# A change to a kernel

A Trainium2 kernel in raw Bass. Each change is traced through the code before it is run; then its result is given, and at the end why.

## The inputs

From the reference program:

~~~python
D_MODEL = 2048
BATCH = 1
SEQ = 256
DEPTH = 2
HEAD_DIM = 128
A_HEADS = 8
A_WIDTH = A_HEADS * HEAD_DIM
DILATED_BRANCHES = ((128, 1), (512, 4), (2048, 16))
A_QBLOCK = 128
B_WIDTH = D_MODEL - A_WIDTH
B_GROUP = 16
B_GROUPS = B_WIDTH // B_GROUP
B_STATE = 64
DT_MIN = 1e-3
DT_MAX = 1e-1
C_HEADS = D_MODEL // HEAD_DIM
C_WIDTH = C_HEADS * HEAD_DIM
GRID_W = 64
NA_ROWS_MAX = 8
NA_COLS = 16
T5_BUCKETS = 32
T5_MAX_DISTANCE = 1024
D_FF = 4 * D_MODEL
RMS_EPS = 1e-6
NEG_INF = -1e30
N_EVEN = (DEPTH + 1) // 2
N_ODD = DEPTH // 2
kernel_name = "hybrid_dilated_s5_neighbourhood_encoder"
_drawn_inputs = setup_inputs
def setup_inputs(seed: int = 0) -> dict:
    key = jax.random.key(seed)
    ks = jax.random.split(key, 22)
    f32 = jnp.float32
    nrm = lambda k, shape, sc: (jax.random.normal(k, shape, f32) * sc)
    lam_im_init = jnp.pi * jnp.arange(B_STATE, dtype=f32)
    return {
        "x": nrm(ks[0], (BATCH, SEQ, D_MODEL), 1.0),
        "t5_bias": nrm(ks[1], (T5_BUCKETS, A_HEADS), 0.5),
        "ab_w_in": nrm(ks[2], (N_EVEN, D_MODEL, 3 * A_WIDTH + B_WIDTH), D_MODEL ** -0.5),
        "ab_w_out": nrm(ks[3], (N_EVEN, A_WIDTH + B_WIDTH, D_MODEL), (A_WIDTH + B_WIDTH) ** -0.5),
        "s5_lam_re": -0.5 + nrm(ks[4], (N_EVEN, 2, B_GROUPS, B_STATE), 0.01),
        "s5_lam_im": lam_im_init + nrm(ks[5], (N_EVEN, 2, B_GROUPS, B_STATE), 0.01),
        "s5_log_step": jax.random.uniform(ks[6], (N_EVEN, 2, B_GROUPS), f32,
                                          minval=math.log(DT_MIN), maxval=math.log(DT_MAX)),
        "s5_b_re": nrm(ks[7], (N_EVEN, B_GROUPS, B_STATE, B_GROUP), (2 * B_GROUP) ** -0.5),
        "s5_b_im": nrm(ks[8], (N_EVEN, B_GROUPS, B_STATE, B_GROUP), (2 * B_GROUP) ** -0.5),
        "s5_c_re": nrm(ks[9], (N_EVEN, 2, B_GROUPS, B_GROUP, B_STATE), (2 * B_STATE) ** -0.5),
        "s5_c_im": nrm(ks[10], (N_EVEN, 2, B_GROUPS, B_GROUP, B_STATE), (2 * B_STATE) ** -0.5),
        "s5_d": nrm(ks[11], (N_EVEN, B_WIDTH), 1.0),
        "s5_w_glu": nrm(ks[12], (N_EVEN, B_WIDTH, B_WIDTH), B_WIDTH ** -0.5),
        "c_w_qkv": nrm(ks[13], (N_ODD, D_MODEL, 3 * C_WIDTH), D_MODEL ** -0.5),
        "c_w_out": nrm(ks[14], (N_ODD, C_WIDTH, D_MODEL), C_WIDTH ** -0.5),
        "c_rpb": nrm(ks[15], (N_ODD, C_HEADS, 2 * NA_ROWS_MAX - 1, 2 * NA_COLS - 1), 0.5),
        "norm_mix": 1.0 + nrm(ks[16], (DEPTH, D_MODEL), 0.02),
        "norm_mlp": 1.0 + nrm(ks[17], (DEPTH, D_MODEL), 0.02),
        "mlp_w1": nrm(ks[18], (DEPTH, D_MODEL, D_FF), D_MODEL ** -0.5),
        "mlp_w2": nrm(ks[19], (DEPTH, D_FF, D_MODEL), D_FF ** -0.5),
        "norm_final": 1.0 + nrm(ks[20], (D_MODEL,), 0.02),
    }
def setup_inputs(seed=0):
    import zlib
    import numpy as np
    out = dict(_drawn_inputs(seed))
    spreads = {}
    factors = {'s5_lam_re': 8.0,
     's5_b_re': 3.516,
     's5_b_im': 3.508,
     's5_c_re': 3.501,
     's5_c_im': 3.49,
     'norm_mix': 6.109,
     'norm_final': 2.842}
    for name, (base, spread) in spreads.items():
        noise = np.random.default_rng([zlib.crc32(name.encode()), seed]).standard_normal(out[name].shape)
        drawn = base * np.exp(spread * noise) if base else spread * noise
        out[name] = __import__('jax').numpy.asarray(drawn.astype(out[name].dtype))
    for name, factor in factors.items():
        out[name] = (out[name] * factor).astype(out[name].dtype)
    return out
~~~

## The kernel

This version passes the check below. Parts that the changes do not touch are left out, as marked.

~~~python
from contextlib import ExitStack
import numpy as np
import concourse.bass as bass
from concourse import mybir
F32 = mybir.dt.float32
F32R = mybir.dt.float32r
ALU = mybir.AluOpType
ACT = mybir.ActivationFunctionType
AX_X = mybir.AxisListType.X
P = 128
D = 2048
T = 256
KT = D // P
HD = 128
HA = 8
HC = 16
FF = 4 * D
QUARTER = FF // 4
CH = 16
NST = 64
NG = 64
NPAIR = NG // 2
PT = 4
NT = NPAIR // PT
GRID_W = 64
ROWS = T // GRID_W
RPB_ROWS, RPB_COLS = 15, 31
RPB_PAD = 127
EPS = 1e-6
NEG = -1e30
SCALE = 1.0 / float(np.sqrt(HD))
BLK = 256
SUBK = 4
RAWK = 8
TB = 16
MAGIC = 12582912.0
TWO_PI = 2.0 * np.pi
# ... lines 38 to 40 left out
GELU_A = 0.044715
GELU_B = float(np.sqrt(2.0 / np.pi))
J_U = 0
J_Q, J_K, J_V = 4, 8, 12
J_GLU = 16
# ... lines 46 to 50 left out
J_END = J_MLP1 + 64
def gelu_tile(q):
    t = (q - 5) // PT
    return t if q >= 5 and (q - 5) % PT == 0 and t < NT else None
def tile0(j):
    return 2 * j + 2 * min(max(j - J_GLU, 0), 2)
X_BEFORE = [0, 16, 80, 96, 160]
# ... lines 58 to 63 left out
SMALL_STEPS = 42
def at_head(o, h, part):
    return o[:, h, part, :] if isinstance(h, int) else o[:, bass.ds(h, 1), part, :].rearrange("p o t -> p (o t)")
def build(nc, ins, out):
    ctx = ExitStack()
    KB = 1024
    arena = (nc.sbuf_base + 31) // 32 * 32
    def at(name, shape, off, dt=F32):
        return nc.alloc_sbuf_tensor_at(name, shape, dt, offset=arena + int(off))
    with ctx:
        def sem(name):
            return ctx.enter_context(nc.semaphore(name))
        raw = at("raw", [P, 4, RAWK, BLK], 0)
        whl = at("whl", [P, 4, SUBK, 2, BLK], 32 * KB, F32R)
        x = at("x", [P, KT, T], 64 * KB)
        act = at("act", [P, KT, 2, T], 80 * KB, F32R)
        half = at("half", [P, 2, T], 112 * KB)
        ysum = at("ysum", [P, 2, T], 114 * KB)
        ident = at("ident", [P, P], 116 * KB)
        ones = at("ones", [P, P], 116.5 * KB)
        gcol = at("gcol", [P, 88], 117 * KB)
        small = at("small", [P, 64], 117.5 * KB)
        eps_c = small[:, 0:1]
        lstep = small[:, 1:2]
        stat = small[:, 8:32].rearrange("p (a k q) -> p a k q", a=2, k=6)
        U0 = 118 * KB
        qk_a = at("qk_a", [P, 2, HA, T], U0)
        v_a = at("v_a", [P, 2, HA * HD], U0 + 16 * KB)
# ... lines 92 to 107 left out
        v_s = at("v_s", [P, 3, 2, T], U0 + 64 * KB, F32R)
        cnat = at("cnat", [P, 2, 2, NT, 2, NST], U0)
        rows = at("rows", [P, 16, 2 * NST], U0 + 16 * KB)
        t5sb = at("t5sb", [HA, 512], U0 + 24 * KB)
        t5tab = at("t5tab", [32, HA], U0 + 26 * KB)
        onehot = at("onehot", [32, 512], U0 + 27 * KB)
        grow = at("grow", [88, P], U0 + 29 * KB)
        xin = at("xin", [P, 2, D], U0 + 40 * KB)
        bnat = at("bnat", [P, 2, NPAIR, 2 * CH], U0 + 56 * KB)
        zt = at("zt", [P, 2, 3, NPAIR, 2], U0 + 72.75 * KB)
        ctmp = at("ctmp", [P, 2, 2, P], U0 + 74.25 * KB)
        rpbw = at("rpbw", [HC, 7, RPB_PAD], U0 + 76.75 * KB)
# ... lines 120 to 134 left out
        psum = ctx.enter_context(nc.psum_tensor("psum", [P, 8, 512], F32))
        t5_dram = nc.dram_tensor("t5_rel", [P, HA, 512], F32).ap()
        rpb_dram = nc.dram_tensor("rpb_pad", [GRID_W, HC, 7 * RPB_PAD], F32).ap()
        raw_in = [sem(f"raw_in{s}") for s in range(4)]
        x_in = sem("x_in")
        small_in = sem("small_in")
        rows_in = sem("rows_in")
        b_in, c_in = sem("b_in"), sem("c_in")
        b_zero = sem("b_zero")
        ones_set = sem("ones_set")
        rpb_zero, rpb_in, rpb_out = sem("rpb_zero"), sem("rpb_in"), sem("rpb_out")
        t5_out = sem("t5_out")
# ... lines 147 to 151 left out
        x_tr = sem("x_tr")
        x_ready = sem("x_ready")
        g_tr, g_ready = sem("g_tr"), sem("g_ready")
        t5_mm, t5_ev = sem("t5_mm"), sem("t5_ev")
        sq_done, ssum_done = sem("sq_done"), sem("ssum_done")
        norm_mm, norm_std, norm_rstd = sem("norm_mm"), sem("norm_std"), sem("norm_rstd")
        nrm_done = sem("nrm_done")
        act_hi, act_ready = sem("act_hi"), sem("act_ready")
        resid_sum = sem("resid_sum")
        relu_sum, relu_sq, hid_hi, hid_ready = sem("relu_sum"), sem("relu_sq"), sem("hid_hi"), sem("hid_ready")
        step_v = sem("step_v")
        step_a = sem("step_a")
        par_tr, par_ready = sem("par_tr"), sem("par_ready")
        b_tr, bt_ready = sem("b_tr"), sem("bt_ready")
# ... lines 166 to 189 left out
        AW = HA * HD
        STREAM = [
# ... lines 192 to 206 left out
        def _(sp):
            def load_bias_c(h, b):
                for r in range(ROWS):
# ... lines 210 to 212 left out
                    dst = bias_c[GRID_W * (r % 2):GRID_W * (r % 2 + 1), b, r // 2, :]
                    sp.dma_start(dst.rearrange("p (r c) -> p r c", r=ROWS), src).then_inc(bias_in[b], 16)
            for tt in range(2):
                sp.dma_start(xin[:, tt, :], ins["x"][0, tt * P:(tt + 1) * P, :]).then_inc(x_in, 16)
            for j0, n, w in STREAM:
                wk = w.rearrange("(k p) n -> p k n", p=P)
                if j0 == 0:
                    for r in range(2 * n):
                        if r >= 4:
                            sp.wait_ge(lo_done, 2 * r - 6)
                        src = wk[:, RAWK * (r % 2):RAWK * (r % 2 + 1), r // 2 * BLK:(r // 2 + 1) * BLK]
                        sp.dma_start(raw[:, r % 4], src).then_inc(raw_in[r % 4], 16)
                    continue
                if j0 == J_QKV1:
                    sp.wait_ge(rpb_out, 16)
                if j0 == J_QKV1:
                    with sp.Fori(0, n // 6) as i:
# ... lines 230 to 255 left out
        def _(pool):
            pchain = [0]
            def link(instruction):
                pchain[0] += 1
                instruction.then_inc(pool_step, 1)
                pool.wait_ge(pool_step, pchain[0])
# ... lines 262 to 265 left out
            def norm_squares(n):
                for kt in range(KT):
                    pool.wait_ge(x_ready, X_BEFORE[n] + kt + 1)
                    if kt == 0:
                        nc.gpsimd.tensor_tensor(ssum[:], x[:, 0], x[:, 0], ALU.mult).then_inc(ssum_done, 1)
                        continue
                    pool.wait_ge(ssum_done, KT * n + kt)
                    nc.gpsimd.tensor_tensor(sq[:], x[:, kt], x[:, kt], ALU.mult).then_inc(sq_done, 1)
                    pool.wait_ge(sq_done, (KT - 1) * n + kt)
                    nc.gpsimd.tensor_tensor(ssum[:], ssum[:], sq[:], ALU.add).then_inc(ssum_done, 1)
            def norm_low(n):
                for kt in range(KT):
                    pool.wait_ge(act_hi, KT * n + kt + 1)
                    nc.gpsimd.tensor_tensor(act[:, kt, 1, :], nrm[:, kt % 4, :], act[:, kt, 0, :].bitcast(F32),
                                            ALU.subtract).then_inc(act_ready, 1)
            norm_squares(0)
            norm_low(0)
            pool.wait_ge(par_ready, 2)
            pool.wait_ge(bt_ready, 4)
            def rot(t, i):
                return t[:, i].rearrange("p d g b -> p (d g) b")
            def angle_add(t, dst, a, b, n, into=None):
                ca, sa = rot(t, 0)[:, :, a:a + n], rot(t, 1)[:, :, a:a + n]
                cb = rot(t, 0)[:, :, b:b + 1].to_broadcast([P, 2 * NPAIR, n])
                sb_ = rot(t, 1)[:, :, b:b + 1].to_broadcast([P, 2 * NPAIR, n])
                tmp = p2[:].rearrange("p s a t -> p (s a t)")[:, 0:2 * NPAIR * n].rearrange("p (g b) -> p g b", b=n)
                co, so = into or (rot(t, 0)[:, :, dst:dst + n], rot(t, 1)[:, :, dst:dst + n])
                link(nc.gpsimd.tensor_tensor(co, ca, cb, ALU.mult))
                link(nc.gpsimd.tensor_tensor(tmp, sa, sb_, ALU.mult))
                link(nc.gpsimd.tensor_tensor(co, co, tmp, ALU.subtract))
                link(nc.gpsimd.tensor_tensor(so, sa, cb, ALU.mult))
                link(nc.gpsimd.tensor_tensor(tmp, ca, sb_, ALU.mult))
                link(nc.gpsimd.tensor_tensor(so, so, tmp, ALU.add))
# ... lines 299 to 314 left out
                angle_add(tab1, n + 1, 1, n, count)
            angle_add(tab1, None, 4, 4, 1, into=[par[:, 1 + k].rearrange("p d g -> p (d g)").unsqueeze(2) for k in range(2)])
            pool.wait_ge(rpb_out, 16)
            pool.wait_ge(f_ready, 4 * NT)
            HT = T // 2
            def table_low(m):
                if m >= 2 * NPAIR:
# ... lines 322 to 361 left out
            norm_squares(4)
        @block.scalar
        def _(a):
            a.dma_start(ident[:], ins["c_ident"]).then_inc(small_in, 16)
            a.dma_start(onehot[:], ins["c_onehot"]).then_inc(small_in, 16)
            a.dma_start(t5tab[:], ins["t5_bias"]).then_inc(small_in, 16)
            a.dma_start(grow[0:32, :], ins["norm_mix"].rearrange("l (k p) -> (l k) p", p=P)).then_inc(small_in, 16)
            a.dma_start(grow[32:64, :], ins["norm_mlp"].rearrange("l (k p) -> (l k) p", p=P)).then_inc(small_in, 16)
            a.dma_start(grow[64:80, :], ins["norm_final"].rearrange("(k p) -> k p", p=P)).then_inc(small_in, 16)
            a.dma_start(grow[80:88, :], ins["s5_d"][0].rearrange("(k p) -> k p", p=P)).then_inc(small_in, 16)
            for twice in range(2):
                cols = slice(NST * twice, NST * (twice + 1))
                a.dma_start(rows[:, 0, cols], ins["s5_lam_re"][0].rearrange("d g s -> (d g) s")).then_inc(rows_in, 16)
                a.dma_start(rows[:, 1, cols], ins["s5_lam_im"][0].rearrange("d g s -> (d g) s")).then_inc(rows_in, 16)
            a.dma_start(lstep, ins["s5_log_step"].rearrange("a d (g o) -> (a d g) o", o=1)).then_inc(rows_in, 16)
            a.wait_ge(b_zero, 1)
            for i, name in enumerate(("s5_b_re", "s5_b_im")):
                src = ins[name][0].rearrange("(r g) s c -> g s r c", g=2)
                for g in range(2):
                    a.dma_start(bnat[g * NST:(g + 1) * NST, i, :, g * CH:(g + 1) * CH], src[g]).then_inc(b_in, 16)
            a.wait_ge(rpb_zero, 1)
            a.dma_start(rpbw[:, :, 48:48 + RPB_COLS], ins["c_rpb"][0, :, 4:11, :]).then_inc(rpb_in, 16)
            for d in range(2):
                for i, name in enumerate(("s5_c_re", "s5_c_im")):
                    src = ins[name][0, d].rearrange("(t g) c s -> (g c) t s", g=8)
                    for twice in range(2):
                        a.dma_start(cnat[:, d, i, :, twice, :], src).then_inc(c_in, 16)
            a.wait_ge(rpb_in, 16)
            a.dma_start(rpb_dram.rearrange("r h n -> h r n"), rpbw[:].rearrange("h r n -> h (r n)").unsqueeze(1)
                        .to_broadcast([HC, GRID_W, 7 * RPB_PAD])).then_inc(rpb_out, 16)
            def raw_uses(i, j0, jb):
                return i * 16 + 16 * ((j0 + jb) // 2 + 1)
            def high(i, j0, jb, s):
                jp = (j0 + jb) % 2
                piece = 2 * jp + s // 2
                if s % 2 == 0:
                    a.wait_ge(raw_in[piece], raw_uses(i, j0, jb))
                if not (isinstance(i, int) and j0 + 2 * i + jb == 0):
                    a.wait_ge(subs_used, i * 8 + (4 * (j0 + jb) + s - 3))
                nc.scalar.activation(whl[:, s, :, 0, :], raw[:, piece, SUBK * (s % 2):SUBK * (s % 2 + 1), :],
                                     ACT.Copy).then_inc(hi_done, 1)
            def take_halves(i, j0, jb, glu_group=None):
                banks = 2 * ((j0 + jb) % 2 if glu_group is None else glu_group)
                done = 4 * (j0 + jb) + (4 if glu_group is None else 2 * glu_group + 2)
                t = tile0(j0 + jb) + (0 if glu_group is None else 2 * glu_group)
                a.wait_ge(subs_used, i * 8 + done)
                for n in range(2):
                    if t + n >= 2:
                        a.wait_ge(tiles_out, i * 4 + (t + n - 1))
                    nc.scalar.activation(half[:, n], psum[:, banks + n, T:2 * T], ACT.Copy).then_inc(half_done, 1)
            def block_step(i, j0, jb, last=False):
                high(i, j0, jb, 3)
                if not last:
                    for s in range(3):
                        high(i, j0, jb + 1, s)
                take_halves(i, j0, jb)
            def norm(n, base):
                a.wait_ge(norm_mm, n + 1)
                nc.scalar.activation(rstd[:], psum[:, 7, 0:T], ACT.Sqrt, bias=eps_c, scale=1.0 / D).then_inc(norm_std, 1)
                if n == 4:
                    return
                for kt in range(KT):
                    a.wait_ge(nrm_done, KT * n + kt + 1)
                    nc.scalar.activation(act[:, kt, 0, :], nrm[:, kt % 4, :], ACT.Copy).then_inc(act_hi, 1)
            def loop_blocks(j0, n, first=False, last=False):
                with a.Fori(1 if first else 0, n // 2 - (1 if last else 0)) as i:
                    block_step(i, j0, 0)
                    block_step(i, j0, 1)
                if last:
                    block_step(n // 2 - 1, j0, 0)
                    block_step(n // 2 - 1, j0, 1, last=True)
            a.wait_ge(rows_in, 16 * 5)
            nc.scalar.activation(lstep, lstep, ACT.Exp).then_inc(step_a, 1)
            a.wait_ge(step_v, 1)
            a.wait_ge(step_a, 1)
            nc.scalar.activation(rows[:, 3], rows[:, 0], ACT.Exp, scale=lstep).then_inc(step_a, 1)
            a.wait_ge(t5_mm, 1)
            nc.scalar.activation(t5sb[:], psum[0:HA, 1, :], ACT.Copy).then_inc(t5_ev, 1)
            a.wait_ge(t5_ev, 1)
            a.dma_start(t5_dram.rearrange("r h n -> h r n"),
                        t5sb[:].unsqueeze(1).to_broadcast([HA, P, 512])).then_inc(t5_out, 16)
            for s in range(3):
                high(0, 0, 0, s)
            a.wait_ge(ones_set, 2)
            norm(0, 0)
            block_step(0, 0, 0)
            for g in range(4):
                a.wait_ge(b_tr, g + 1)
                nc.scalar.activation(bt[:, 2 * g:2 * g + 2].rearrange("p t i s -> p (t i s)"), psum[:, 6 + g % 2, :],
                                     ACT.Copy).then_inc(bt_ready, 1)
            for j in range(1, 4):
                block_step(0, j, 0)
# ... lines 454 to 558 left out
            for f in range(NT):
                a.wait_ge(glu_out, f + 1)
                nc.scalar.activation(act[:, NT + f, 0, :], u[:, f], ACT.Copy, scale=0.25).then_inc(ob_hi, 1)
            loop_blocks(J_OUT0, 8)
            norm(1, 0)
            for k in range(8):
                loop_blocks(J_MLP0 + 8 * k, 8)
            norm(2, 0)
            a.dma_start(neg_c[:], ins["c_neg_c"]).then_inc(mask_in, 16)
            def outs_high_c(turn, pair):
                for b in range(2):
                    h = turn * 4 + (2 * pair + b)
                    out_high(h + HA, b, at_head(o_c, h, 0))
# ... lines 572 to 598 left out
            take_halves(0, J_OUT1, 0)
            block_step(0, J_OUT1, 1)
            loop_blocks(J_OUT1, 8, first=True)
            norm(3, 0)
            for k in range(8):
                loop_blocks(J_MLP1 + 8 * k, 8, last=(k == 7))
            norm(4, 0)
            for g in range(8):
                a.wait_ge(fin_tr, g + 1)
                nc.scalar.activation(outs[:, g], psum[:, g % 4, :], ACT.Copy).then_inc(fin_ev, 1)
        @block.vector
        def _(v):
            vchain = [0]
            def link(instruction):
                vchain[0] += 1
                instruction.then_inc(step_v, 1)
                v.wait_ge(step_v, vchain[0])
            def ts(dst, src, c0, c1, op0=ALU.mult, op1=ALU.add):
                return nc.vector.tensor_scalar(dst, src, c0, c1, op0, op1)
            def tt(dst, s0, s1, op):
                return nc.vector.tensor_tensor(dst, s0, s1, op)
            def stt(dst, s0, c, s1, op0, op1):
                return nc.vector.scalar_tensor_tensor(out=dst, in0=s0, scalar=c, in1=s1, op0=op0, op1=op1)
            R = [rows[:, k] for k in range(16)]
# ... lines 623 to 628 left out
            link(stt(R[5], R[4], -C1, R[2], ALU.mult, ALU.add))
            link(stt(R[5], R[4], -C2, R[5], ALU.mult, ALU.add))
            link(stt(R[5], R[4], -C3, R[5], ALU.mult, ALU.add))
            link(nc.vector.tensor_scalar(R[5], R[5], 0.25, None, ALU.mult))
            link(tt(R[6], R[5], R[5], ALU.mult))
            link(nc.vector.tensor_scalar(R[7], R[6], 1.0 / 362880, None, ALU.mult))
            for c in (-1.0 / 5040, 1.0 / 120, -1.0 / 6):
                link(stt(R[7], R[7], c, R[6], ALU.add, ALU.mult))
            link(stt(R[7], R[7], 1.0, R[5], ALU.add, ALU.mult))
            link(nc.vector.tensor_scalar(R[8], R[6], -1.0 / 3628800, None, ALU.mult))
            for c in (1.0 / 40320, -1.0 / 720, 1.0 / 24, -0.5):
                link(stt(R[8], R[8], c, R[6], ALU.add, ALU.mult))
            link(nc.vector.tensor_scalar(R[8], R[8], 1.0, None, ALU.add))
            for s_, c_, s2, c2 in ((7, 8, 11, 8), (11, 8, 13, 14)):
                link(stt(R[s2], R[s_], 2.0, R[c_], ALU.mult, ALU.mult))
                link(stt(R[12], R[s_], -2.0, R[s_], ALU.mult, ALU.mult))
                link(nc.vector.tensor_scalar(R[c2], R[12], 1.0, None, ALU.add))
            v.wait_ge(step_a, 2)
            link(tt(R[9], R[3], R[14], ALU.mult))
            link(nc.vector.tensor_scalar(R[9], R[9], 1.0, None, ALU.subtract))
            link(tt(R[10], R[3], R[13], ALU.mult))
            link(tt(R[12], R[0], R[0], ALU.mult))
            link(tt(R[11], R[1], R[1], ALU.mult))
            link(tt(R[12], R[12], R[11], ALU.add))
            link(nc.vector.reciprocal(R[12], R[12]))
            link(tt(R[5], R[9], R[0], ALU.mult))
            link(tt(R[6], R[10], R[1], ALU.mult))
            link(tt(R[5], R[5], R[6], ALU.add))
            link(tt(R[5], R[5], R[12], ALU.mult))
            link(tt(R[6], R[10], R[0], ALU.mult))
            link(tt(R[7], R[9], R[1], ALU.mult))
            link(tt(R[6], R[6], R[7], ALU.subtract))
            link(tt(R[6], R[6], R[12], ALU.mult))
            link(nc.vector.memset(zt[:], 0.0))
            assert vchain[0] == SMALL_STEPS, vchain[0]
            for g in range(KT // 2):
                v.wait_ge(x_tr, g + 1)
                nc.vector.tensor_copy(x[:, 2 * g:2 * g + 2].rearrange("p k t -> p (k t)"),
                                      psum[:, 4 + g % 4, :]).then_inc(x_ready, 2)
            v.wait_ge(g_tr, 1)
            nc.vector.tensor_copy(gcol[:], psum[:, 0, 0:88]).then_inc(g_ready, 1)
            def low(i, j0, jb, s):
                jp = (j0 + jb) % 2
                piece = 2 * jp + s // 2
                v.wait_ge(hi_done, i * 8 + (4 * (j0 + jb) + s + 1))
                tt(whl[:, s, :, 1, :], raw[:, piece, SUBK * (s % 2):SUBK * (s % 2 + 1), :],
                   whl[:, s, :, 0, :].bitcast(F32), ALU.subtract).then_inc(lo_done, 1)
# ... lines 676 to 681 left out
            def store(dst_of):
                def evac(i, j0, jb):
                    for n in range(2):
                        tile_sum(i, j0, jb, n, dst_of(i, j0, jb, n))
                return evac
# ... lines 687 to 716 left out
            def block_step(i, j0, jb, evac, last=False):
                low(i, j0, jb, 3)
                if not last:
                    for s in range(3):
                        low(i, j0, jb + 1, s)
                evac(i, j0, jb)
            def loop_blocks(j0, n, evac, first=False, last=False):
                if first:
                    block_step(0, j0, 0, evac)
                    block_step(0, j0, 1, evac)
                with v.Fori(1 if first else 0, n // 2 - (1 if last else 0)) as i:
                    block_step(i, j0, 0, evac)
                    block_step(i, j0, 1, evac)
                if last:
                    block_step(n // 2 - 1, j0, 0, evac)
                    block_step(n // 2 - 1, j0, 1, evac, last=True)
            def norm(n, gains):
                v.wait_ge(norm_std, n + 1)
                nc.vector.reciprocal(rstd[:], rstd[:]).then_inc(norm_rstd, 1)
                v.wait_ge(norm_rstd, n + 1)
                for kt in range(KT):
                    if n == 4:
                        dst = xfin[:, kt]
                    else:
                        dst = nrm[:, kt % 4]
                        if kt >= 4:
                            v.wait_ge(act_ready, KT * n + kt - 3)
                    stt(dst, x[:, kt], gcol[:, gains + kt:gains + kt + 1], rstd[:], ALU.mult, ALU.mult) \
                        .then_inc(nrm_done, 1)
            for s in range(3):
                low(0, 0, 0, s)
            v.wait_ge(g_ready, 1)
            norm(0, 0)
            v.wait_ge(t5_out, 16)
            u_store = store(lambda i, j0, jb, n: u[:, 2 * (j0 + jb - J_U) + n])
            block_step(0, 0, 0, u_store)
            v.wait_ge(par_tr, 1)
# ... lines 754 to 758 left out
            for g in range(2):
# ... lines 760 to 762 left out
                for k, src, sign in ((0, zr, 1.0), (1, zi, -1.0), (2, zr, -1.0)):
                    nc.vector.tensor_scalar(zt[s_, :, k, :, g], src, sign, None, ALU.mult).then_inc(par_ready, 1)
            block_step(0, 1, 0, u_store)
            block_step(0, 2, 0, u_store)
            v.wait_ge(par_ready, 8)
            v.wait_ge(x_tr, 8)
            for c in range(2 * NT):
                d, t = c // NT, c % NT
# ... lines 771 to 1000 left out
            norm(4, 64)
        @block.tensor
        def _(pe):
            pe.wait_ge(small_in, 16 * 7)
            pe.transpose(psum[:, 0, 0:88], grow[:, :], ident[0:88, 0:88]).then_inc(g_tr, 1)
            pe.matmul(psum[0:HA, 1, :], t5tab[:], onehot[:], start=True, stop=True).then_inc(t5_mm, 1)
            pe.wait_ge(x_in, 32)
            for g in range(KT // 2):
                if g >= 4:
                    pe.wait_ge(x_ready, 2 * (g - 3))
                for k in range(2):
                    for tt_ in range(2):
                        kt = 2 * g + k
                        last = pe.transpose(psum[:, 4 + g % 4, k * T + tt_ * P:k * T + (tt_ + 1) * P],
                                            xin[:, tt_, kt * P:(kt + 1) * P], ident[:])
                last.then_inc(x_tr, 1)
            def norm(n):
                pe.wait_ge(ssum_done, KT * (n + 1))
                pe.matmul(psum[:, 7, 0:T], ones[:], ssum[:], start=True, stop=True).then_inc(norm_mm, 1)
            def block_mm(i, j0, jb, operand, ready, token_major=False, between=None):
                banks = 2 * ((j0 + jb) % 2)
# ... lines 1022 to 1045 left out
            def by_count(semaphore, base, group=2):
                def ready(kt):
                    if kt % group == 0:
                        pe.wait_ge(semaphore, base + kt + group)
                return ready
            def nothing(kt):
                pass
            def loop_blocks(j0, n, operand, ready, token_major=False):
                with pe.Fori(0, n // 2) as i:
                    block_mm(i, j0, 0, operand, ready, token_major)
                    block_mm(i, j0, 1, operand, ready, token_major)
            pe.wait_ge(ones_set, 1)
            pe.wait_ge(x_ready, 16)
            norm(0)
            pe.wait_ge(g_ready, 1)
            pe.wait_ge(t5_ev, 1)
            block_mm(0, 0, 0, act, by_count(act_ready, 0))
            pe.wait_ge(step_v, SMALL_STEPS)
            pe.wait_ge(step_a, 2)
            for k, src in enumerate((3, 14, 13, 5, 6)):
                last = pe.transpose(psum[:, 4 + k // 4, (k % 4) * P:(k % 4 + 1) * P], rows[:, src], ident[:])
            last.then_inc(par_tr, 1)
            pe.wait_ge(b_in, 16 * 4)
            pe.wait_ge(norm_std, 1)
            for g in range(4):
                if g >= 2:
                    pe.wait_ge(bt_ready, g - 1)
                for k in range(4):
                    t, i = 2 * g + k // 2, k % 2
                    last = pe.transpose(psum[:, 6 + g % 2, k * P:(k + 1) * P],
                                        bnat[:, i, PT * t:PT * (t + 1), :].rearrange("p r c -> p (r c)"), ident[:])
                last.then_inc(b_tr, 1)
            block_mm(0, 1, 0, act, nothing)
            block_mm(0, 2, 0, act, nothing)
            pe.wait_ge(c_in, 16 * 8)
            pe.wait_ge(par_ready, 8)
            for c in range(2 * NT):
                d, t = c // NT, c % NT
# ... lines 1084 to 1237 left out
            norm(4)
            for g in range(8):
                q4, tt_ = g // 2, g % 2
                pe.wait_ge(nrm_done, 4 * KT + 4 * q4 + 4)
                if g >= 4:
                    pe.wait_ge(fin_ev, g - 3)
                for k in range(4):
# ... lines 1245 to 1247 left out
def shape_constants():
# ... lines 1249 to 1254 left out
    ok = np.tile(ok, (ROWS, ROWS))
# ... lines 1256 to 1268 left out
INPUTS = ["x", "t5_bias", "ab_w_in", "ab_w_out", "s5_lam_re", "s5_lam_im", "s5_log_step", "s5_b_re", "s5_b_im",
          "s5_c_re", "s5_c_im", "s5_d", "s5_w_glu", "c_w_qkv", "c_w_out", "c_rpb", "norm_mix", "norm_mlp",
          "mlp_w1", "mlp_w2", "norm_final"]
def kernel(**inputs):
# ... lines 1273 to 1276 left out
    ins = {name: nc.dram_tensor(f"in_{name}", a.shape, F32, kind="ExternalInput").ap() for name, a in arrays.items()}
    out = nc.dram_tensor("out_0", (1, T, D), F32, kind="ExternalOutput").ap()
# ... lines 1279 to 1282 left out
~~~

## The check

Each version is built for the chip and then run in the instruction-level simulator with its race detector on. The run must end, and the outputs must be finite and agree with the reference within bounds. A version can fail by a data race, a semaphore race, a deadlock, NaN or inf, wrong values, a read of memory that it has not written, or a refusal by the build. The simulator fills memory that was never written with NaN and refuses most reads of bytes that still belong to an earlier tile.

## Change 1, to the kernel above

~~~diff
--- before.py
+++ after.py
@@ -76,6 +76,7 @@
         raw = at("raw", [P, 4, RAWK, BLK], 0)
         whl = at("whl", [P, 4, SUBK, 2, BLK], 32 * KB, F32R)
         x = at("x", [P, KT, T], 64 * KB)
+        xn = at("xn", [P, 2, D], 64 * KB)
         act = at("act", [P, KT, 2, T], 80 * KB, F32R)
         half = at("half", [P, 2, T], 112 * KB)
         ysum = at("ysum", [P, 2, T], 114 * KB)
@@ -85,6 +86,7 @@
         small = at("small", [P, 64], 117.5 * KB)
         eps_c = small[:, 0:1]
         lstep = small[:, 1:2]
+        tok = small[:, 2:6]
         stat = small[:, 8:32].rearrange("p (a k q) -> p a k q", a=2, k=6)
         U0 = 118 * KB
         qk_a = at("qk_a", [P, 2, HA, T], U0)
@@ -108,10 +110,10 @@
         v_s = at("v_s", [P, 3, 2, T], U0 + 64 * KB, F32R)
         cnat = at("cnat", [P, 2, 2, NT, 2, NST], U0)
         rows = at("rows", [P, 16, 2 * NST], U0 + 16 * KB)
-        t5sb = at("t5sb", [HA, 512], U0 + 24 * KB)
-        t5tab = at("t5tab", [32, HA], U0 + 26 * KB)
-        onehot = at("onehot", [32, 512], U0 + 27 * KB)
-        grow = at("grow", [88, P], U0 + 29 * KB)
+        t5sb = at("t5sb", [HA, 512], U0 + 70.5 * KB)
+        t5tab = at("t5tab", [32, HA], U0 + 88.75 * KB)
+        onehot = at("onehot", [32, 512], U0 + 86.75 * KB)
+        grow = at("grow", [88, P], U0 + 69 * KB)
         xin = at("xin", [P, 2, D], U0 + 40 * KB)
         bnat = at("bnat", [P, 2, NPAIR, 2 * CH], U0 + 56 * KB)
         zt = at("zt", [P, 2, 3, NPAIR, 2], U0 + 72.75 * KB)
@@ -136,8 +138,10 @@
         t5_dram = nc.dram_tensor("t5_rel", [P, HA, 512], F32).ap()
         rpb_dram = nc.dram_tensor("rpb_pad", [GRID_W, HC, 7 * RPB_PAD], F32).ap()
         raw_in = [sem(f"raw_in{s}") for s in range(4)]
-        x_in = sem("x_in")
-        small_in = sem("small_in")
+        x_in = [sem("x_in0"), sem("x_in1")]
+        ident_in, gain_in, t5_in = sem("ident_in"), sem("gain_in"), sem("t5_in")
+        tok_sq, tok_std, tok_inv, xn_done = sem("tok_sq"), sem("tok_std"), sem("tok_inv"), sem("xn_done")
+        xn_tr = sem("xn_tr")
         rows_in = sem("rows_in")
         b_in, c_in = sem("b_in"), sem("c_in")
         b_zero = sem("b_zero")
@@ -213,11 +217,13 @@
                     dst = bias_c[GRID_W * (r % 2):GRID_W * (r % 2 + 1), b, r // 2, :]
                     sp.dma_start(dst.rearrange("p (r c) -> p r c", r=ROWS), src).then_inc(bias_in[b], 16)
             for tt in range(2):
-                sp.dma_start(xin[:, tt, :], ins["x"][0, tt * P:(tt + 1) * P, :]).then_inc(x_in, 16)
+                sp.dma_start(xin[:, tt, :], ins["x"][0, tt * P:(tt + 1) * P, :]).then_inc(x_in[tt], 16)
             for j0, n, w in STREAM:
                 wk = w.rearrange("(k p) n -> p k n", p=P)
                 if j0 == 0:
                     for r in range(2 * n):
+                        if r == 1:
+                            sp.wait_ge(rows_in, 16 * 5)
                         if r >= 4:
                             sp.wait_ge(lo_done, 2 * r - 6)
                         src = wk[:, RAWK * (r % 2):RAWK * (r % 2 + 1), r // 2 * BLK:(r // 2 + 1) * BLK]
@@ -269,17 +275,15 @@
                     if kt == 0:
                         nc.gpsimd.tensor_tensor(ssum[:], x[:, 0], x[:, 0], ALU.mult).then_inc(ssum_done, 1)
                         continue
-                    pool.wait_ge(ssum_done, KT * n + kt)
+                    pool.wait_ge(ssum_done, KT * (n - 1) + kt)
                     nc.gpsimd.tensor_tensor(sq[:], x[:, kt], x[:, kt], ALU.mult).then_inc(sq_done, 1)
-                    pool.wait_ge(sq_done, (KT - 1) * n + kt)
+                    pool.wait_ge(sq_done, (KT - 1) * (n - 1) + kt)
                     nc.gpsimd.tensor_tensor(ssum[:], ssum[:], sq[:], ALU.add).then_inc(ssum_done, 1)
             def norm_low(n):
                 for kt in range(KT):
                     pool.wait_ge(act_hi, KT * n + kt + 1)
                     nc.gpsimd.tensor_tensor(act[:, kt, 1, :], nrm[:, kt % 4, :], act[:, kt, 0, :].bitcast(F32),
                                             ALU.subtract).then_inc(act_ready, 1)
-            norm_squares(0)
-            norm_low(0)
             pool.wait_ge(par_ready, 2)
             pool.wait_ge(bt_ready, 4)
             def rot(t, i):
@@ -315,6 +319,7 @@
                 angle_add(tab1, n + 1, 1, n, count)
             angle_add(tab1, None, 4, 4, 1, into=[par[:, 1 + k].rearrange("p d g -> p (d g)").unsqueeze(2) for k in range(2)])
             pool.wait_ge(rpb_out, 16)
+            pool.wait_ge(t5_out, 16)
             pool.wait_ge(f_ready, 4 * NT)
             HT = T // 2
             def table_low(m):
@@ -362,33 +367,27 @@
             norm_squares(4)
         @block.scalar
         def _(a):
-            a.dma_start(ident[:], ins["c_ident"]).then_inc(small_in, 16)
-            a.dma_start(onehot[:], ins["c_onehot"]).then_inc(small_in, 16)
-            a.dma_start(t5tab[:], ins["t5_bias"]).then_inc(small_in, 16)
-            a.dma_start(grow[0:32, :], ins["norm_mix"].rearrange("l (k p) -> (l k) p", p=P)).then_inc(small_in, 16)
-            a.dma_start(grow[32:64, :], ins["norm_mlp"].rearrange("l (k p) -> (l k) p", p=P)).then_inc(small_in, 16)
-            a.dma_start(grow[64:80, :], ins["norm_final"].rearrange("(k p) -> k p", p=P)).then_inc(small_in, 16)
-            a.dma_start(grow[80:88, :], ins["s5_d"][0].rearrange("(k p) -> k p", p=P)).then_inc(small_in, 16)
+            a.dma_start(ident[:], ins["c_ident"]).then_inc(ident_in, 16)
+            a.dma_start(grow[0:32, :], ins["norm_mix"].rearrange("l (k p) -> (l k) p", p=P)).then_inc(gain_in, 16)
+            a.dma_start(grow[32:64, :], ins["norm_mlp"].rearrange("l (k p) -> (l k) p", p=P)).then_inc(gain_in, 16)
+            a.dma_start(grow[64:80, :], ins["norm_final"].rearrange("(k p) -> k p", p=P)).then_inc(gain_in, 16)
+            a.dma_start(grow[80:88, :], ins["s5_d"][0].rearrange("(k p) -> k p", p=P)).then_inc(gain_in, 16)
             for twice in range(2):
                 cols = slice(NST * twice, NST * (twice + 1))
                 a.dma_start(rows[:, 0, cols], ins["s5_lam_re"][0].rearrange("d g s -> (d g) s")).then_inc(rows_in, 16)
                 a.dma_start(rows[:, 1, cols], ins["s5_lam_im"][0].rearrange("d g s -> (d g) s")).then_inc(rows_in, 16)
             a.dma_start(lstep, ins["s5_log_step"].rearrange("a d (g o) -> (a d g) o", o=1)).then_inc(rows_in, 16)
-            a.wait_ge(b_zero, 1)
-            for i, name in enumerate(("s5_b_re", "s5_b_im")):
-                src = ins[name][0].rearrange("(r g) s c -> g s r c", g=2)
-                for g in range(2):
-                    a.dma_start(bnat[g * NST:(g + 1) * NST, i, :, g * CH:(g + 1) * CH], src[g]).then_inc(b_in, 16)
-            a.wait_ge(rpb_zero, 1)
-            a.dma_start(rpbw[:, :, 48:48 + RPB_COLS], ins["c_rpb"][0, :, 4:11, :]).then_inc(rpb_in, 16)
-            for d in range(2):
-                for i, name in enumerate(("s5_c_re", "s5_c_im")):
-                    src = ins[name][0, d].rearrange("(t g) c s -> (g c) t s", g=8)
-                    for twice in range(2):
-                        a.dma_start(cnat[:, d, i, :, twice, :], src).then_inc(c_in, 16)
-            a.wait_ge(rpb_in, 16)
-            a.dma_start(rpb_dram.rearrange("r h n -> h r n"), rpbw[:].rearrange("h r n -> h (r n)").unsqueeze(1)
-                        .to_broadcast([HC, GRID_W, 7 * RPB_PAD])).then_inc(rpb_out, 16)
+            a.wait_ge(ones_set, 2)
+            for tt in range(2):
+                a.wait_ge(x_in[tt], 16)
+                nc.scalar.activation(xn[:, tt], xin[:, tt], ACT.Square, accum_out=tok[:, tt:tt + 1]).then_inc(tok_sq, 1)
+            a.wait_ge(tok_sq, 2)
+            nc.scalar.activation(tok[:, 0:2], tok[:, 0:2], ACT.Sqrt, bias=eps_c, scale=1.0 / D).then_inc(tok_std, 1)
+            a.wait_ge(rows_in, 16 * 5)
+            nc.scalar.activation(lstep, lstep, ACT.Exp).then_inc(step_a, 1)
+            a.wait_ge(step_v, 1)
+            a.wait_ge(step_a, 1)
+            nc.scalar.activation(rows[:, 3], rows[:, 0], ACT.Exp, scale=lstep).then_inc(step_a, 1)
             def raw_uses(i, j0, jb):
                 return i * 16 + 16 * ((j0 + jb) // 2 + 1)
             def high(i, j0, jb, s):
@@ -415,13 +414,13 @@
                     for s in range(3):
                         high(i, j0, jb + 1, s)
                 take_halves(i, j0, jb)
-            def norm(n, base):
-                a.wait_ge(norm_mm, n + 1)
+            def norm(n):
+                a.wait_ge(norm_mm, n)
                 nc.scalar.activation(rstd[:], psum[:, 7, 0:T], ACT.Sqrt, bias=eps_c, scale=1.0 / D).then_inc(norm_std, 1)
                 if n == 4:
                     return
                 for kt in range(KT):
-                    a.wait_ge(nrm_done, KT * n + kt + 1)
+                    a.wait_ge(nrm_done, KT * (n - 1) + kt + 1)
                     nc.scalar.activation(act[:, kt, 0, :], nrm[:, kt % 4, :], ACT.Copy).then_inc(act_hi, 1)
             def loop_blocks(j0, n, first=False, last=False):
                 with a.Fori(1 if first else 0, n // 2 - (1 if last else 0)) as i:
@@ -430,21 +429,37 @@
                 if last:
                     block_step(n // 2 - 1, j0, 0)
                     block_step(n // 2 - 1, j0, 1, last=True)
-            a.wait_ge(rows_in, 16 * 5)
-            nc.scalar.activation(lstep, lstep, ACT.Exp).then_inc(step_a, 1)
-            a.wait_ge(step_v, 1)
-            a.wait_ge(step_a, 1)
-            nc.scalar.activation(rows[:, 3], rows[:, 0], ACT.Exp, scale=lstep).then_inc(step_a, 1)
+            for s in range(3):
+                high(0, 0, 0, s)
+            a.dma_start(onehot[:], ins["c_onehot"]).then_inc(t5_in, 16)
+            a.dma_start(t5tab[:], ins["t5_bias"]).then_inc(t5_in, 16)
+            a.wait_ge(b_zero, 1)
+            for i, name in enumerate(("s5_b_re", "s5_b_im")):
+                src = ins[name][0].rearrange("(r g) s c -> g s r c", g=2)
+                for g in range(2):
+                    a.dma_start(bnat[g * NST:(g + 1) * NST, i, :, g * CH:(g + 1) * CH], src[g]).then_inc(b_in, 16)
+            a.wait_ge(rpb_zero, 1)
+            a.dma_start(rpbw[:, :, 48:48 + RPB_COLS], ins["c_rpb"][0, :, 4:11, :]).then_inc(rpb_in, 16)
+            for d in range(2):
+                for i, name in enumerate(("s5_c_re", "s5_c_im")):
+                    src = ins[name][0, d].rearrange("(t g) c s -> (g c) t s", g=8)
+                    for twice in range(2):
+                        a.dma_start(cnat[:, d, i, :, twice, :], src).then_inc(c_in, 16)
+            a.wait_ge(rpb_in, 16)
+            a.dma_start(rpb_dram.rearrange("r h n -> h r n"), rpbw[:].rearrange("h r n -> h (r n)").unsqueeze(1)
+                        .to_broadcast([HC, GRID_W, 7 * RPB_PAD])).then_inc(rpb_out, 16)
+            for kt in range(KT):
+                a.wait_ge(xn_tr, kt // 2 + 1)
+                if kt == 0:
+                    a.wait_ge(g_ready, 1)
+                nc.scalar.activation(act[:, kt, 0, :], psum[:, 4 + kt // 2 % 4, kt % 2 * T:(kt % 2 + 1) * T], ACT.Copy,
+                                     scale=gcol[:, kt:kt + 1]).then_inc(act_hi, 1)
+            block_step(0, 0, 0)
             a.wait_ge(t5_mm, 1)
-            nc.scalar.activation(t5sb[:], psum[0:HA, 1, :], ACT.Copy).then_inc(t5_ev, 1)
+            nc.scalar.activation(t5sb[:], psum[0:HA, 7, :], ACT.Copy).then_inc(t5_ev, 1)
             a.wait_ge(t5_ev, 1)
             a.dma_start(t5_dram.rearrange("r h n -> h r n"),
                         t5sb[:].unsqueeze(1).to_broadcast([HA, P, 512])).then_inc(t5_out, 16)
-            for s in range(3):
-                high(0, 0, 0, s)
-            a.wait_ge(ones_set, 2)
-            norm(0, 0)
-            block_step(0, 0, 0)
             for g in range(4):
                 a.wait_ge(b_tr, g + 1)
                 nc.scalar.activation(bt[:, 2 * g:2 * g + 2].rearrange("p t i s -> p (t i s)"), psum[:, 6 + g % 2, :],
@@ -560,10 +575,10 @@
                 a.wait_ge(glu_out, f + 1)
                 nc.scalar.activation(act[:, NT + f, 0, :], u[:, f], ACT.Copy, scale=0.25).then_inc(ob_hi, 1)
             loop_blocks(J_OUT0, 8)
-            norm(1, 0)
+            norm(1)
             for k in range(8):
                 loop_blocks(J_MLP0 + 8 * k, 8)
-            norm(2, 0)
+            norm(2)
             a.dma_start(neg_c[:], ins["c_neg_c"]).then_inc(mask_in, 16)
             def outs_high_c(turn, pair):
                 for b in range(2):
@@ -599,10 +614,10 @@
             take_halves(0, J_OUT1, 0)
             block_step(0, J_OUT1, 1)
             loop_blocks(J_OUT1, 8, first=True)
-            norm(3, 0)
+            norm(3)
             for k in range(8):
                 loop_blocks(J_MLP1 + 8 * k, 8, last=(k == 7))
-            norm(4, 0)
+            norm(4)
             for g in range(8):
                 a.wait_ge(fin_tr, g + 1)
                 nc.scalar.activation(outs[:, g], psum[:, g % 4, :], ACT.Copy).then_inc(fin_ev, 1)
@@ -629,42 +644,12 @@
             link(stt(R[5], R[4], -C1, R[2], ALU.mult, ALU.add))
             link(stt(R[5], R[4], -C2, R[5], ALU.mult, ALU.add))
             link(stt(R[5], R[4], -C3, R[5], ALU.mult, ALU.add))
-            link(nc.vector.tensor_scalar(R[5], R[5], 0.25, None, ALU.mult))
-            link(tt(R[6], R[5], R[5], ALU.mult))
-            link(nc.vector.tensor_scalar(R[7], R[6], 1.0 / 362880, None, ALU.mult))
-            for c in (-1.0 / 5040, 1.0 / 120, -1.0 / 6):
-                link(stt(R[7], R[7], c, R[6], ALU.add, ALU.mult))
-            link(stt(R[7], R[7], 1.0, R[5], ALU.add, ALU.mult))
-            link(nc.vector.tensor_scalar(R[8], R[6], -1.0 / 3628800, None, ALU.mult))
-            for c in (1.0 / 40320, -1.0 / 720, 1.0 / 24, -0.5):
-                link(stt(R[8], R[8], c, R[6], ALU.add, ALU.mult))
-            link(nc.vector.tensor_scalar(R[8], R[8], 1.0, None, ALU.add))
-            for s_, c_, s2, c2 in ((7, 8, 11, 8), (11, 8, 13, 14)):
-                link(stt(R[s2], R[s_], 2.0, R[c_], ALU.mult, ALU.mult))
-                link(stt(R[12], R[s_], -2.0, R[s_], ALU.mult, ALU.mult))
-                link(nc.vector.tensor_scalar(R[c2], R[12], 1.0, None, ALU.add))
-            v.wait_ge(step_a, 2)
-            link(tt(R[9], R[3], R[14], ALU.mult))
-            link(nc.vector.tensor_scalar(R[9], R[9], 1.0, None, ALU.subtract))
-            link(tt(R[10], R[3], R[13], ALU.mult))
-            link(tt(R[12], R[0], R[0], ALU.mult))
-            link(tt(R[11], R[1], R[1], ALU.mult))
-            link(tt(R[12], R[12], R[11], ALU.add))
-            link(nc.vector.reciprocal(R[12], R[12]))
-            link(tt(R[5], R[9], R[0], ALU.mult))
-            link(tt(R[6], R[10], R[1], ALU.mult))
-            link(tt(R[5], R[5], R[6], ALU.add))
-            link(tt(R[5], R[5], R[12], ALU.mult))
-            link(tt(R[6], R[10], R[0], ALU.mult))
-            link(tt(R[7], R[9], R[1], ALU.mult))
-            link(tt(R[6], R[6], R[7], ALU.subtract))
-            link(tt(R[6], R[6], R[12], ALU.mult))
-            link(nc.vector.memset(zt[:], 0.0))
-            assert vchain[0] == SMALL_STEPS, vchain[0]
-            for g in range(KT // 2):
-                v.wait_ge(x_tr, g + 1)
-                nc.vector.tensor_copy(x[:, 2 * g:2 * g + 2].rearrange("p k t -> p (k t)"),
-                                      psum[:, 4 + g % 4, :]).then_inc(x_ready, 2)
+            v.wait_ge(tok_std, 1)
+            nc.vector.reciprocal(tok[:, 2:4], tok[:, 0:2]).then_inc(tok_inv, 1)
+            v.wait_ge(tok_inv, 1)
+            for tt_ in range(2):
+                nc.vector.tensor_scalar(xn[:, tt_], xin[:, tt_], tok[:, 2 + tt_:3 + tt_], None, ALU.mult) \
+                    .then_inc(xn_done, 1)
             v.wait_ge(g_tr, 1)
             nc.vector.tensor_copy(gcol[:], psum[:, 0, 0:88]).then_inc(g_ready, 1)
             def low(i, j0, jb, s):
@@ -731,9 +716,9 @@
                     block_step(n // 2 - 1, j0, 0, evac)
                     block_step(n // 2 - 1, j0, 1, evac, last=True)
             def norm(n, gains):
-                v.wait_ge(norm_std, n + 1)
+                v.wait_ge(norm_std, n)
                 nc.vector.reciprocal(rstd[:], rstd[:]).then_inc(norm_rstd, 1)
-                v.wait_ge(norm_rstd, n + 1)
+                v.wait_ge(norm_rstd, n)
                 for kt in range(KT):
                     if n == 4:
                         dst = xfin[:, kt]
@@ -746,8 +731,42 @@
             for s in range(3):
                 low(0, 0, 0, s)
             v.wait_ge(g_ready, 1)
-            norm(0, 0)
-            v.wait_ge(t5_out, 16)
+            for kt in range(KT):
+                v.wait_ge(act_hi, 2 * (kt // 2 + 1))
+                stt(act[:, kt, 1, :], psum[:, 4 + kt // 2 % 4, kt % 2 * T:(kt % 2 + 1) * T], gcol[:, kt:kt + 1],
+                    act[:, kt, 0, :].bitcast(F32), ALU.mult, ALU.subtract).then_inc(act_ready, 1)
+            link(nc.vector.tensor_scalar(R[5], R[5], 0.25, None, ALU.mult))
+            link(tt(R[6], R[5], R[5], ALU.mult))
+            link(nc.vector.tensor_scalar(R[7], R[6], 1.0 / 362880, None, ALU.mult))
+            for c in (-1.0 / 5040, 1.0 / 120, -1.0 / 6):
+                link(stt(R[7], R[7], c, R[6], ALU.add, ALU.mult))
+            link(stt(R[7], R[7], 1.0, R[5], ALU.add, ALU.mult))
+            link(nc.vector.tensor_scalar(R[8], R[6], -1.0 / 3628800, None, ALU.mult))
+            for c in (1.0 / 40320, -1.0 / 720, 1.0 / 24, -0.5):
+                link(stt(R[8], R[8], c, R[6], ALU.add, ALU.mult))
+            link(nc.vector.tensor_scalar(R[8], R[8], 1.0, None, ALU.add))
+            for s_, c_, s2, c2 in ((7, 8, 11, 8), (11, 8, 13, 14)):
+                link(stt(R[s2], R[s_], 2.0, R[c_], ALU.mult, ALU.mult))
+                link(stt(R[12], R[s_], -2.0, R[s_], ALU.mult, ALU.mult))
+                link(nc.vector.tensor_scalar(R[c2], R[12], 1.0, None, ALU.add))
+            v.wait_ge(step_a, 2)
+            link(tt(R[9], R[3], R[14], ALU.mult))
+            link(nc.vector.tensor_scalar(R[9], R[9], 1.0, None, ALU.subtract))
+            link(tt(R[10], R[3], R[13], ALU.mult))
+            link(tt(R[12], R[0], R[0], ALU.mult))
+            link(tt(R[11], R[1], R[1], ALU.mult))
+            link(tt(R[12], R[12], R[11], ALU.add))
+            link(nc.vector.reciprocal(R[12], R[12]))
+            link(tt(R[5], R[9], R[0], ALU.mult))
+            link(tt(R[6], R[10], R[1], ALU.mult))
+            link(tt(R[5], R[5], R[6], ALU.add))
+            link(tt(R[5], R[5], R[12], ALU.mult))
+            link(tt(R[6], R[10], R[0], ALU.mult))
+            link(tt(R[7], R[9], R[1], ALU.mult))
+            link(tt(R[6], R[6], R[7], ALU.subtract))
+            link(tt(R[6], R[6], R[12], ALU.mult))
+            link(nc.vector.memset(zt[:], 0.0))
+            assert vchain[0] == SMALL_STEPS, vchain[0]
             u_store = store(lambda i, j0, jb, n: u[:, 2 * (j0 + jb - J_U) + n])
             block_step(0, 0, 0, u_store)
             v.wait_ge(par_tr, 1)
@@ -763,6 +782,10 @@
                 for k, src, sign in ((0, zr, 1.0), (1, zi, -1.0), (2, zr, -1.0)):
                     nc.vector.tensor_scalar(zt[s_, :, k, :, g], src, sign, None, ALU.mult).then_inc(par_ready, 1)
             block_step(0, 1, 0, u_store)
+            for g in range(KT // 2):
+                v.wait_ge(x_tr, g + 1)
+                nc.vector.tensor_copy(x[:, 2 * g:2 * g + 2].rearrange("p k t -> p (k t)"),
+                                      psum[:, 4 + g % 4, :]).then_inc(x_ready, 2)
             block_step(0, 2, 0, u_store)
             v.wait_ge(par_ready, 8)
             v.wait_ge(x_tr, 8)
@@ -1001,21 +1024,23 @@
             norm(4, 64)
         @block.tensor
         def _(pe):
-            pe.wait_ge(small_in, 16 * 7)
+            pe.wait_ge(ident_in, 16)
+            pe.wait_ge(gain_in, 16 * 4)
             pe.transpose(psum[:, 0, 0:88], grow[:, :], ident[0:88, 0:88]).then_inc(g_tr, 1)
-            pe.matmul(psum[0:HA, 1, :], t5tab[:], onehot[:], start=True, stop=True).then_inc(t5_mm, 1)
-            pe.wait_ge(x_in, 32)
-            for g in range(KT // 2):
-                if g >= 4:
-                    pe.wait_ge(x_ready, 2 * (g - 3))
+            def transpose_x(src, g):
                 for k in range(2):
                     for tt_ in range(2):
                         kt = 2 * g + k
                         last = pe.transpose(psum[:, 4 + g % 4, k * T + tt_ * P:k * T + (tt_ + 1) * P],
-                                            xin[:, tt_, kt * P:(kt + 1) * P], ident[:])
-                last.then_inc(x_tr, 1)
+                                            src[:, tt_, kt * P:(kt + 1) * P], ident[:])
+                return last
+            pe.wait_ge(xn_done, 2)
+            for g in range(KT // 2):
+                if g >= 4:
+                    pe.wait_ge(act_ready, 2 * (g - 3))
+                transpose_x(xn, g).then_inc(xn_tr, 1)
             def norm(n):
-                pe.wait_ge(ssum_done, KT * (n + 1))
+                pe.wait_ge(ssum_done, KT * n)
                 pe.matmul(psum[:, 7, 0:T], ones[:], ssum[:], start=True, stop=True).then_inc(norm_mm, 1)
             def block_mm(i, j0, jb, operand, ready, token_major=False, between=None):
                 banks = 2 * ((j0 + jb) % 2)
@@ -1054,19 +1079,17 @@
                 with pe.Fori(0, n // 2) as i:
                     block_mm(i, j0, 0, operand, ready, token_major)
                     block_mm(i, j0, 1, operand, ready, token_major)
-            pe.wait_ge(ones_set, 1)
-            pe.wait_ge(x_ready, 16)
-            norm(0)
             pe.wait_ge(g_ready, 1)
-            pe.wait_ge(t5_ev, 1)
             block_mm(0, 0, 0, act, by_count(act_ready, 0))
+            pe.wait_ge(t5_in, 32)
+            pe.matmul(psum[:HA, 7, :], t5tab[:], onehot[:], start=True, stop=True).then_inc(t5_mm, 1)
             pe.wait_ge(step_v, SMALL_STEPS)
             pe.wait_ge(step_a, 2)
             for k, src in enumerate((3, 14, 13, 5, 6)):
                 last = pe.transpose(psum[:, 4 + k // 4, (k % 4) * P:(k % 4 + 1) * P], rows[:, src], ident[:])
             last.then_inc(par_tr, 1)
             pe.wait_ge(b_in, 16 * 4)
-            pe.wait_ge(norm_std, 1)
+            pe.wait_ge(t5_ev, 1)
             for g in range(4):
                 if g >= 2:
                     pe.wait_ge(bt_ready, g - 1)
@@ -1076,7 +1099,16 @@
                                         bnat[:, i, PT * t:PT * (t + 1), :].rearrange("p r c -> p (r c)"), ident[:])
                 last.then_inc(b_tr, 1)
             block_mm(0, 1, 0, act, nothing)
+            for g in range(KT // 2):
+                if g >= 4:
+                    pe.wait_ge(x_ready, 2 * (g - 3))
+                elif g >= 2:
+                    pe.wait_ge(bt_ready, 4)
+                else:
+                    pe.wait_ge(par_ready, 8)
+                transpose_x(xin, g).then_inc(x_tr, 1)
             block_mm(0, 2, 0, act, nothing)
+            pe.wait_ge(x_ready, KT)
             pe.wait_ge(c_in, 16 * 8)
             pe.wait_ge(par_ready, 8)
             for c in range(2 * NT):
~~~

### Trace

1. Hunks in order.
- `xn` [P,2,D] is declared at 64 KB, the address of `x`.
- `tok` is `small[:, 2:6]`.
- `t5sb`, `t5tab`, `onehot` and `grow` move to U0+70.5, 88.75, 86.75 and 69 KB.
- Semaphores: `x_in` becomes a pair, `small_in` splits into `ident_in`, `gain_in` and `t5_in`, and `tok_sq`, `tok_std`, `tok_inv`, `xn_done` and `xn_tr` are new.
- SP: weight load r=1 waits for `rows_in` 80.
- Pool: `ssum_done` and `sq_done` bases drop by one norm, norm 0 goes, and a `t5_out` wait is added.
- Scalar: DMAs are reordered, token Square and Sqrt are added, `norm` waits are rebased, `act` high parts come from banks 4 to 7, and the t5 copy comes from bank 7.
- Vector: the reciprocal and `xn` scaling are added, the small chain moves later, `norm` waits are rebased, low parts come from PSUM, and the `x` copies move after block 1.
- PE: `xn` transposes are added, the t5 matmul goes to bank 7, `norm` is rebased, and the `xin` transposes move between blocks 1 and 2.

2. Are the token statistics ordered? Scalar waits `ones_set` 2, then `x_in[tt]` 16. It writes a discarded Square into `xn[:, tt]` and the sums into `tok[:, 0:2]`. It waits `tok_sq` 2, takes the Sqrt in place, and increments `tok_std`. Vector waits `tok_std` 1, writes `tok[:, 2:4]`, waits `tok_inv` 1, and overwrites `xn`. The Square's writes to `xn` are complete by then, since `tok_std` follows `tok_sq` 2. `tok` takes columns 2 to 5, while `lstep` is column 1 and `stat` starts at 8. Closed.

3. Does `x` over `xn` clash? Both are 16 KB per partition. Vector writes `x` only after `v.wait_ge(x_tr, g + 1)`. That increment is attached to a PE transpose issued after every `xn` transpose and after block 1. The Trainium skill's TensorE page says matmuls complete in program order. The last `xn` reader is therefore done. Closed.

4. Banks 4 to 7 under the new `act` path.
- Trip g=0: PE fills bank 4, and `xn_tr` becomes 1. Scalar reads kt 0 and 1, bringing `act_hi` to 2. Vector waits `2 * (kt // 2 + 1)` = 2, so it reads bank 4 only after both Scalar reads; it then raises `act_ready` to 2.
- Trip g=4: PE waits `act_ready` 2 and refills bank 4.
- Trip g=7: PE waits 8, which covers kt 6 and 7 of bank 7.

No two engines share a bank at once, which is the PSUM collision the Trainium skill's PSUM page describes. The `scalar_tensor_tensor` has one PSUM tensor input, its other tensor is SBUF, and its output is SBUF, so the operands are legal. `gcol` is ready for Scalar by `g_ready` and for Vector by the same wait. Closed.

5. The t5 matmul in bank 7. Block 0 uses `by_count(act_ready, 0)`, whose last wait is 16, at kt=14. The body of `block_mm` is partly left out; taken with its `ready` argument, all bank 7 readers have finished. Scalar copies the bank and raises `t5_ev`, and PE waits `t5_ev` 1 before the `bnat` transposes reach bank 7. `t5_in` reaches 32 from two DMAs that Scalar issues before its `act` loop, so PE's wait is fed. Closed.

6. Does the start form a waiting cycle? Scalar waits `step_v` 1 after its Sqrt. Vector's first links precede its `tok_std` wait. Vector's later `step_a` 2 wait needs the Exp of `rows[:, 3]`, which Scalar issues before the three `high` calls. PE's `step_v` 42 comes after block 0, and Vector supplies the rest of the chain after its sixteen low parts. Lines 623 to 628 are left out. No cycle appears in the printed waits.

7. The delayed `xin` transposes. For g=0 and 1, PE waits `par_ready` 8, when Vector has read banks 4 and 5. For g=2 and 3 it waits `bt_ready` 4, covering banks 6 and 7. From g=4 it waits `x_ready` 2, 4, 6, 8. Vector copies after block 1, so `x_ready` reaches 16. `xin` now lives longer, while Pool starts after `par_ready` 2 and `bt_ready` 4; the addresses of `tab1` and `p2` are left out. The neighbours of the relocated small buffers are also partly left out, so both remain unresolved.

8. Counts after removal of norm 0. Each former increment must be followed to every wait.
- `ssum_done`: norm n starts at 16(n-1). Pool waits `KT * (n - 1) + kt`, and PE waits `KT * n`. They agree.
- `sq_done`: 15 per norm, base 15(n-1). It agrees.
- `norm_mm`, `norm_std` and `norm_rstd`: one per norm, so waits for n agree.
- `act_hi` and `act_ready`: still 16 each for the first normalisation, now from Scalar and Vector. Pool's `KT * n + kt + 1` for n=1 starts at 17, which agrees.
- `x_ready`: still 16 from the eight copies, matching `X_BEFORE[1]`.
- `nrm_done`: followed next.

9. Who increments `nrm_done`? Vector's `norm` does so, at `stt(dst, x[:, kt], ...).then_inc(nrm_done, 1)`, 16 per call. Formerly norms 0 to 4 gave 80. Now norm 0 is replaced by a loop that increments `act_ready`. The count is 16 after norm 1, 32 after norm 2, 48 after norm 3, and 64 after norm 4. Scalar is rebased to `KT * (n - 1) + kt + 1`: for n=3 it ranges from 33 to 48, as supplied.

10. Is PE's consumer rebased? The closing PE code reads `pe.wait_ge(nrm_done, 4 * KT + 4 * q4 + 4)`. The diff's last hunk ends near the `c_in` wait, far before it, so this line is unchanged. At g=0, q4=0 and the wait is for 68. At g=2 it is for 72, and at g=6 for 80. The largest supply is 64.

11. Could a left-out line supply the missing 16? In the passing code Scalar's norm n waits for exactly `KT * n + kt + 1`, and PE's last wait is 80, equal to five norms of 16. An extra increment before a norm would let Scalar's wait pass before Vector wrote `nrm`, so five norms account for the count. The diff itself rebases Scalar on supply from norms 1 to 4 only. No new line increments `nrm_done`.

12. Consequence. Vector finishes norm 4, leaving `nrm_done` at 64. PE stops at 68, so `fin_tr` does not rise. Scalar stops at `a.wait_ge(fin_tr, 1)`, and the output is not written. Nothing remaining can increment `nrm_done`.

13. Forecast: the stuck final wait is certain on every schedule that reaches it, since 64 never meets 68. Address overlaps in left-out layout lines could be met earlier as a race, but no printed line shows one. The expected first failure is a hang at the final PE transposes.

Verdict before the run: it deadlocks (chance of passing: 3 in 100).

### Result

The version deadlocked.

~~~text
DeadlockException: Deadlock detected!
simulate(): machine quiescent with 45 timeline(s) still parked — deadlock:
  core 0 I-1154: parked on SemWait { wait: SyncWait { sync_type: semaphore, id: 203, ant_name: Some("fin_ev"), wait_mode: sem_ge_imm, wait_value: Some(1), wait_reg: None }, receive_overhead_ns: 0 }
  core 0 I-16833: parked on SemWait { wait: SyncWait { sync_type: semaphore, id: 139, ant_name: Some("nrm_done"), wait_mode: sem_ge_imm, wait_value: Some(68), wait_reg: None }, receive_overhead_ns: 29 }
~~~

## Trying a fix

Steps 9 to 12 found this fault. I-16833, parked on `nrm_done` at 68, is PE's first closing wait, `4 * KT + 4 * q4 + 4` with q4=0; four norms supply 64. I-1154 waits for `fin_ev` 1, downstream. The repair rebases this one wait to `3 * KT`, giving 52 to 64.

~~~diff
--- before.py
+++ after.py
@@ -1271,5 +1271,5 @@
             for g in range(8):
                 q4, tt_ = g // 2, g % 2
-                pe.wait_ge(nrm_done, 4 * KT + 4 * q4 + 4)
+                pe.wait_ge(nrm_done, 3 * KT + 4 * q4 + 4)
                 if g >= 4:
                     pe.wait_ge(fin_ev, g - 3)
~~~

Norm 4 raises `nrm_done` from 48 to 64, so waits for 52, 56, 60 and 64 each cover the four `xfin` slices that one q4 reads. No instruction or buffer is added. Reaching the last wait without a reported race suggests that the earlier rebased counts and relocated buffers hold. What remains is a wrong value or a race in the closing transposes and stores, which had not yet run. Chance of passing: 88 in 100.

The patched version passed the check.

The run confirms that rebasing this one wait cures the deadlock in the simulator; the patched version was not run on a chip. The patch gives up nothing of the change and adds no order. The forecast's "Reaching the last wait" is false: PE had stopped at the first of eight closing waits. That one q4 reads four `xfin` slices is a reading of lines 1245 to 1247, which are left out.

## Why change 1 failed

The rule comes from the code: a `wait_ge` passes only when increments reach its value, so an absolute count can be met only while the increments that remain still add up to it. Before the change, five calls of Vector's `norm` supplied the 80 that the closing waits ask for; after it, four supply 64. A chip would hang too, since the Trainium skill's hang page names unsatisfiable semaphore waits as a cause.

The trace in hindsight. Steps 9 and 10 decided it. Step 11 bounded what a left-out line could add before Scalar's last `nrm_done` wait, in norm 3; that nothing later brings the count to 68 is shown by the parked wait. Step 12 gave the consequence that the message's `fin_ev` line fits.

Step 7 left open the longer life of `xin` and the neighbours of the moved small buffers; those, block 1's waits and lines 623 to 628 rested on left-out lines. The patched version keeps these placements, and its pass answers those doubts for the simulator only.

To carry over. When a change removes one call of a helper that increments a counting semaphore, list every wait on that semaphore on every engine, including absolute counts outside the helper such as the last loop of PE, and compare each with the count that `nrm_done` or its like now reaches at the event which that wait must follow. A wait above that count can hang, and one below it can pass too early.
